# A change to a kernel

A Trainium2 kernel in raw Bass. Each change is traced through the code before it is run; then its result is given, and at the end why.

## The inputs

From the reference program:

~~~python
D_MODEL = 1024
BATCH = 1
SEQ = 1024
DEPTH = 1
DEC_BATCH = 8
DEC_SEQ = 8
PAST_LEN = 1024
PAGE_SIZE = 128
MIX_WIDTH = D_MODEL
LRU_WIDTH = MIX_WIDTH // 2
LRU_BLOCKS = 8
LRU_BLOCK = LRU_WIDTH // LRU_BLOCKS
CONV_WIDTH = 4
LRU_C = 8.0
ATTN_HEADS = 8
HEAD_DIM = (MIX_WIDTH - LRU_WIDTH) // ATTN_HEADS
KV_HEADS = 2
GROUP = ATTN_HEADS // KV_HEADS
WINDOW = 128
ROPE_THETA = 10000.0
N_MEM = 256
X_HEADS = 4
X_HEAD_DIM = D_MODEL // X_HEADS
D_FF = 2816
EPS = 1e-6
Q_WIDTH = ATTN_HEADS * HEAD_DIM
KV_WIDTH = KV_HEADS * HEAD_DIM
IN_COLS = 2 * LRU_WIDTH + Q_WIDTH + 2 * KV_WIDTH
kernel_name = 'hymba_rglru_swa_macaron_memxattn_step'
~~~

The reference program's inputs, by name, type and shape:

~~~text
x_prompt: float32 [1, 1024, 1024]
x_sample: float32 [8, 8, 1024]
mem_prompt: float32 [1, 256, 1024]
cache_mem_k: float32 [1, 8, 256, 4, 256]
cache_mem_v: float32 [1, 8, 256, 4, 256]
cache_swa_k: float32 [1, 8, 128, 2, 64]
cache_swa_v: float32 [1, 8, 128, 2, 64]
state_conv: float32 [1, 8, 3, 512]
state_lru_h: float32 [1, 8, 512]
g_ffn1: float32 [1, 1024]
w1_gate: float32 [1, 1024, 2816]
w1_up: float32 [1, 1024, 2816]
w1_down: float32 [1, 2816, 1024]
g_mix: float32 [1, 1024]
w_in: float32 [1, 1024, 1792]
conv_w: float32 [1, 4, 512]
conv_b: float32 [1, 512]
w_a: float32 [1, 8, 64, 64]
b_a: float32 [1, 512]
w_i: float32 [1, 8, 64, 64]
b_i: float32 [1, 512]
lam: float32 [1, 512]
sink: float32 [1, 8]
g_lru_out: float32 [1, 512]
g_attn_out: float32 [1, 512]
w_out: float32 [1, 1024, 1024]
g_xattn: float32 [1, 1024]
g_mem: float32 [1, 1024]
w_cq: float32 [1, 1024, 1024]
w_ck: float32 [1, 1024, 1024]
w_cv: float32 [1, 1024, 1024]
w_co: float32 [1, 1024, 1024]
g_ffn2: float32 [1, 1024]
w2_gate: float32 [1, 1024, 2816]
w2_up: float32 [1, 1024, 2816]
w2_down: float32 [1, 2816, 1024]
g_final: float32 [1024]
~~~

## The kernel

This version passes the check below. Parts that the changes do not touch are left out, as marked.

~~~python
from contextlib import ExitStack
import numpy as np
import concourse.bass as bass
from concourse import mybir
F32 = mybir.dt.float32
F32R = mybir.dt.float32r
ALU = mybir.AluOpType
ACT = mybir.ActivationFunctionType
AX_X = mybir.AxisListType.X
P = 128
D = 1024
KT = D // P
SEQ = 1024
NS, LS = 8, 8
TS = NS * LS
T = TS + SEQ
FF = 2816
FT = FF // P
FI = FT // 2
LRU = 512
LT = LRU // P
HD = 64
NH = 8
WIN = 128
NB = SEQ // WIN
KVH = 2
GRP = NH // KVH
NM = 256
XH = 4
XD = D // XH
EPS = 1e-6
IN_T = (2 * LRU + NH * HD + 2 * KVH * HD) // P
NEG = -1.0e30
CH = [(0, 288), (288, 512), (800, 288)]
# ... lines 35 to 40 stand in the diff
TH = T // 2
TQ = T // 4
assert TQ * 4 == T and TQ <= 512
STEPS = 7
W_SLOT = (4, 5, 2, 3, 0, 1, 6)
BANKS = (0, 1, 0, 2, 1, 3, 2)
OPENS = (True, True, False, True, False, True, False)
EVICTS = 6
U2, C11, U3, C22, C21, C12 = range(1, EVICTS + 1)
QUADS = 2 * (FI - 1)
DOWN = ((0, 8), (8, 18), (18, 22))
DOWN_ORDER = (1, 0, 2)
SLICES = [(g, ci, DOWN_ORDER[ci], k) for g in range(2) for ci in range(NC) for k in range(*DOWN[g])]
LAST_SLICES = [(c, k) for c in range(NC) for k in range(*DOWN[2])]
N_SL = len(SLICES)
MADE = [0, 1]
for _i in range(N_SL):
    MADE += [_i + 2] if _i + 2 < N_SL else []
    MADE += [N_SL + _i - 40] if 40 <= _i < 52 else []
POS = {v: n for n, v in enumerate(MADE)}
MADE_BY = [sum(1 for v in MADE if v <= min(_i + 2, N_SL - 1) or N_SL <= v <= N_SL + _i - 40) for _i in range(N_SL)]
SWAPS = 4
QK = GRP + 1
HALF_HEADS = NH // 2
def row_pieces(c):
    o, n = CH[c]
    spans = [(NB, 0, TS)] + [(b, TS + b * WIN, WIN) for b in range(NB)]
    pieces = []
    for col, at_, w in spans:
        lo, hi = max(at_, o), min(at_ + w, o + n)
        if lo < hi:
            pieces.append((col, lo - at_, hi - lo, lo - o))
    return pieces
DOWN_BANKS = (6, 7, 0, 3, 1, 4, 2, 5)
COLS = {}
_n = 0
for _name, _w in [("g_ffn1", KT), ("g_mix", KT), ("g_xattn", KT), ("g_ffn2", KT), ("g_mem", KT), ("g_final", KT),
                  ("g_cat", KT), ("conv_w", 4 * LT), ("conv_b", LT), ("b_a", LT),
                  ("b_i", LT), ("lam", LT), ("sink", NH), ("sink_s", 4), ("h0", LT * NS), ("hist", LT * NS * 3)]:
    COLS[_name] = (_n, _w)
    _n += _w
NCST = _n
SM_CP, SM_CS, SM_HP, SM_HS = 0, LT * 3, LT * 3 + LT * NS * 3, LT * 3 + LT * NS * 3 + LT
NSM = SM_HS + LT * NS
PAIR_IN, PAIR_KV, PAIR_OUT, PAIR_CQ, PAIR_CO, PAIRS = 0, 7, 15, 19, 23, 27
GROUPS = [(PAIR_IN, PAIR_KV, 0, NC), (PAIR_KV, PAIR_OUT, 7 * NC, 0), (PAIR_OUT, PAIRS, 7 * NC, NC)]
# ... lines 87 to 91 left out
NORMS = ("ffn1", "mix", "mem", "lru", "xattn", "ffn2", "final")
_SQUARES = {"ffn1": NC * KT, "lru": 2 * LT, "mem": 1, "final": NC * KT}
SQ0 = {k: sum(_SQUARES.get(j, 2 * KT) for j in NORMS[:n]) for n, k in enumerate(NORMS)}
SUM0 = {k: sum(1 if j == "mem" else NC for j in NORMS[:n]) for n, k in enumerate(NORMS)}
SPLIT0 = {k: n * NC * KT for n, k in enumerate(("ffn1", "mix", "cat", "xattn", "co", "ffn2"))}
# ... lines 97 to 121 left out
    def __init__(self, eng, sem, base=0):
        self.eng, self.sem, self.base, self.n = eng, sem, base, 0
# ... lines 124 to 129 left out
def build(nc, t_in, t_out):
    ctx = ExitStack()
    with ctx:
        def sem(name):
            return ctx.enter_context(nc.semaphore(name))
# ... lines 135 to 140 left out
        ROW = 4 * T
# ... lines 142 to 174 left out
        t2_hi, t2_lo = (at(f"t2_{h}", [P, KH, TH], P0 + i * 2 * ROW, F32R) for i, h in enumerate(("hi", "lo")))
        t1_hi, t1_lo = (at(f"t1_{h}", [P, KH, TH], P0 + (4 + i * 2) * ROW, F32R) for i, h in enumerate(("hi", "lo")))
        t4_hi, t4_lo = (at(f"t4_{h}", [P, KH, TH], P0 + (8 + i * 2) * ROW, F32R) for i, h in enumerate(("hi", "lo")))
# ... lines 178 to 201 left out
        mix = at("mix", [P, IN_T, T], P0)
# ... lines 203 to 220 left out
        bd = at("bd", [P, LT, 2, P], P0 + M_V * ROW)
        mem_kT = at("mem_kT", [P, KT, NM], P0 + M_G * ROW)
        mem_v = at("mem_v", [P, 2, D], P0 + M_G * ROW + 8192)
        mem_sq = at("mem_sq", [P, KT, NM], P0 + M_Q * ROW)
        mem_raw = at("mem_raw", [P, KT, NM], P0 + (M_Q + 2) * ROW)
# ... lines 226 to 262 left out
        kx_hi = at("kx_hi", [P, 2, KT, P], P0 + M_K * ROW, F32R)
        kx_lo = at("kx_lo", [P, 2, KT, P], P0 + M_K * ROW + 8192, F32R)
        assert P0 + M_K * ROW + 16384 <= ACC0
        cat_lo = at("cat_lo", [P, LT, T], P0 + M_U * ROW, F32R)
# ... lines 267 to 281 left out
        y_s = here("y_s", [P, NM])
        ck_T = [at("ck_T0", [P, KT, NM], ACC0), here("ck_T1", [P, KT, NM])]
        cv_n = [here(f"cv_n{s}", [P, 2, D]) for s in range(2)]
        y = at("y", [P, KT, T], A0)
        y_id = at("y_id", [P, P], A0 + KT * ROW)
        eps = lrup[:, 0, 0:1]
        rms_col = [lrup[:, 1 + c, :] for c in range(NC)]
        ps = ctx.enter_context(nc.psum_tensor("ps", [P, 8, 512], F32))
        def c_(name, j=0, n=1):
            o, w = COLS[name]
            return cst[:, o + j:o + j + n]
        cst_in = sem("cst_in")
        bd_in = sem("bd_in")
        x_in = [sem(f"x_in{c}") for c in range(NC)]
        ones_set = sem("ones_set")
        dve_own = sem("dve_own")
        act_hi_done, act_lo_done = sem("act_hi_done"), sem("act_lo_done")
        memn_hi_done, memn_lo_done = sem("memn_hi_done"), sem("memn_lo_done")
        sq_done, sq_used = sem("sq_done"), sem("sq_used")
        ssq_mm, ssq_ev = sem("ssq_mm"), sem("ssq_ev")
        rms_done, rstd_done = sem("rms_done"), sem("rstd_done")
        F_TOTAL = dict(gu_in=32, gu1_in=32, raw_in0=16 * (FI - 1), raw_in1=16 * (FI - 1), cv_a=4, cv_hi=2, cv_lo=2,
                       gate_mm=2 * NC, gate_ev=2 * NC, gate_n=NC, up_mm=2 * NC, up_ev=2 * NC, silu=2 * NC + 4 * (FI - 1),
                       hid_f=2 * NC + 4 * (FI - 1), hid_out=32 * FI, xg=KT, t_sum=8, t_hi=8, t_lo=8,
                       w_sum=4 * QUADS, w_hi=STEPS * QUADS, w_lo=STEPS * QUADS, quad_mm=STEPS * QUADS,
                       quad_ev=EVICTS * QUADS, p1_kept=QUADS, scaled=3 * QUADS // 2, up_own=3 * QUADS // 2,
                       dn_in0=16 * 12, dn_in1=16 * 10, dn_hi=FT, dn_lo=FT, hr_in0=16 * 33, hr_in1=16 * 33,
                       hs_hi=N_SL + 12, hs_lo=N_SL + 12, hs_mm=N_SL - 2 * NC, dn_mm=3 * NC * KT, dn_ev=3 * NC * KT,
                       x_again=16 * KT)
        shared = {k: sem(f"ffn_{k}") for k in F_TOTAL}
        ffn = {"ffn1": {"n": 0, **shared}, "ffn2": {"n": 1, **shared}}
        def upto(f, name, v):
            return v + f["n"] * F_TOTAL[name]
        def slice_used(f, i):
            g, ci, c, k = SLICES[i]
            a, b = DOWN[g]
            if k == b - 1:
                return f["dn_mm"], upto(f, "dn_mm", (g * NC + ci + 1) * KT)
            return f["hs_mm"], upto(f, "hs_mm", i - (g * NC + ci) + 1)
        w_in = [sem(f"w_in{s}") for s in range(2)]
        w_split = [sem(f"w_split{s}") for s in range(2)]
        w_mm = [sem(f"w_mm{s}") for s in range(2)]
        w_pool = sem("w_pool")
        STAGES = ("in", "out", "cq", "co")
        g_ev = {k: sem(f"{k}_ev") for k in STAGES}
        conv_done = sem("conv_done")
# ... lines 328 to 333 stand in the diff
        lru_a = sem("lru_a")
        lru_h = sem("lru_h")
        lru_q = sem("lru_q")
        lru_s = sem("lru_s")
        lru_y = sem("lru_y")
        lru_normed, mem_normed, attn_normed = sem("lru_normed"), sem("mem_normed"), sem("attn_normed")
        swa_tab = sem("swa_tab")
        rope_tab = sem("rope_tab")
        swap_in = [sem(f"swap_in{i}") for i in range(SWAPS)]
        swap_s_in = sem("swap_s_in")
        kw_hi_made = sem("kw_hi_made")
        asq_mm, s_sq, attn_root, attn_inv, attn_row = (
            sem("asq_mm"), sem("s_sq"), sem("attn_root"), sem("attn_inv"), sem("attn_row"))
        rope_done = sem("rope_done")
        sc_mm, sc_taken = sem("sc_mm"), sem("sc_taken")
        nmax_done, exp_done, p_done = sem("nmax_done"), sem("exp_done"), sem("p_done")
        pt_mm, pt_ev = sem("pt_mm"), sem("pt_ev")
        vt_mm, vt_ev = sem("vt_mm"), sem("vt_ev")
        pv_mm, o_ev = sem("pv_mm"), sem("o_ev")
        mem_mm, kv_ev = sem("mem_mm"), sem("kv_ev")
        swa_own = sem("swa_own")
        mem_in = sem("mem_in")
        x_kept = sem("x_kept")
        x_back = [sem(f"x_back{m}") for m in range(KT)]
        kvc_in = sem("kvc_in")
        s_mm, s_rope, s_nmax, s_exp, s_p = (
            sem("s_mm"), sem("s_rope"), sem("s_nmax"), sem("s_exp"), sem("s_p"))
        s_taken, s_pt_ev, s_o_ev = sem("s_taken"), sem("s_pt_ev"), sem("s_o_ev")
        x_tab = sem("x_tab")
        ck_in = [sem(f"ck_in{s}") for s in range(2)]
        cv_in = [sem(f"cv_in{s}") for s in range(2)]
        xq_st = sem("xq_st")
        x_sc_mm, x_nmax, x_exp, x_p = sem("x_sc_mm"), sem("x_nmax"), sem("x_exp"), sem("x_p")
        x_turned = sem("x_turned")
        x_pt_mm, x_pt_ev, xp_ev = sem("x_pt_mm"), sem("x_pt_ev"), sem("xp_ev")
        y_mm, y_ev = sem("y_mm"), sem("y_ev")
        x_pv_mm, x_o_ev, x_own = sem("x_pv_mm"), sem("x_o_ev"), sem("x_own")
        y_done, y_tab, eps_set, row_mm = sem("y_done"), sem("y_tab"), sem("eps_set"), sem("row_mm")
        stored = sem("stored")
        block = ctx.enter_context(nc.Block())
        def pair_src(s, p):
            return t_in["w_plain"][s, p, :, :, :]
        @block.sync
        def _(sp):
            def load_first(f, w, m, done):
                for i in range(2):
# ... lines 380 to 453 left out
            for c, (o, n) in enumerate(CH):
# ... lines 455 to 468 left out
            sp.dma_start(bd[:, :, :, :], t_in["bd"]).then_inc(bd_in, 16)
            load_pairs(3, PAIR_KV)
            def load_swap(b):
                cols = slice(b * WIN + TS, (b + 1) * WIN + TS) if b < NB else slice(0, TS)
                to, done = (swap[b % SWAPS], swap_in[b % SWAPS]) if b < NB else (swap_s, swap_s_in)
                half = HD // 2
                for r in range(P // half):
                    sp.dma_start(to[r * half:(r + 1) * half, :, :],
                                 mix[(r ^ 1) * half:((r ^ 1) + 1) * half, M_Q:M_Q + QK, cols]).then_inc(done, 16)
# ... lines 478 to 504 left out
            for m in range(KT):
# ... lines 506 to 508 left out
                sp.dma_start(x[:, m, :], t_in["x_keep"][:, m, :]).then_inc(x_back[m], 16)
# ... lines 510 to 542 left out
            for c, (o, n) in enumerate(CH):
# ... lines 544 to 548 left out
        def _(pool):
            def split_short(raw, hi, lo, steps, last, both=True):
                one = ones[:, :].unsqueeze(1).to_broadcast([P, SHORT, P])
                for k in range(0, KT, SHORT):
                    r = slice(k, k + SHORT)
# ... lines 554 to 557 left out
            def split_first(f):
# ... lines 559 to 561 left out
                for i, k in enumerate(("gate0", "up0")):
# ... lines 563 to 582 left out
            def lru_scale(ct):
                if ct == 0:
                    pool.wait_ge(rstd_done, SUM0["lru"] + NC)
                for q in range(4):
                    r = slice(q * T // 4, (q + 1) * T // 4)
                    ins = pool.tensor_tensor(mix[:, M_U + ct, r], mix[:, M_U + ct, r], lru_rstd[:, r], ALU.mult)
# ... lines 589 to 621 left out
            for c, (o, n) in enumerate(CH):
# ... lines 623 to 635 left out
        def _(pe):
            def three(out, pairs, first, last, goes_on=False):
                ins = None
                for n, (wh, wl, ah, al) in enumerate(pairs):
# ... lines 640 to 740 left out
            def down(f):
                for i, (g, ci, c, k) in enumerate(SLICES):
# ... lines 743 to 768 left out
            def down_end(f):
                pe.wait_ge(f["dn_lo"], upto(f, "dn_lo", FT))
                for n_ in range(KT * NC):
                    c, m = divmod(n_, KT)
                    bank = DOWN_BANKS[n_ % 8]
                    if n_ < 8:
                        pe.wait_ge(f["dn_ev"], upto(f, "dn_ev", (2 * NC - 1) * KT + bank + 1))
                    else:
                        pe.wait_ge(f["dn_ev"], upto(f, "dn_ev", 2 * NC * KT + n_ - 8 + 1))
                    down_part(f, c, m, bank)
            def down_last(f):
                def sum_final(c):
# ... lines 781 to 791 left out
                    for k in range(COLUMNS[c]):
                        for n, (src, at_) in enumerate(parts):
# ... lines 794 to 810 left out
                for n_ in range(KT * NC):
                    c, m = divmod(n_, KT)
                    bank = LAST_BANKS[n_ % 6]
                    if n_ < 6:
                        pe.wait_ge(f["dn_ev"], upto(f, "dn_ev", (2 * NC - 1) * KT + bank + 1))
                    else:
                        pe.wait_ge(f["dn_ev"], upto(f, "dn_ev", 2 * NC * KT + n_ - 6 + 1))
# ... lines 818 to 820 left out
                            pe.wait_ge(f["dn_ev"], upto(f, "dn_ev", 2 * NC * KT))
                        sum_final(c - 1)
                    if c and m == 4:
                        row_final(c - 1)
                sum_final(NC - 1)
                row_final(NC - 1)
            def ffn_layer(f, key, before, after, last):
                conventional(f, key, before, after)
                quad(f, Quad(0))
                quad(f, Quad(1))
                with pe.Fori(1, QUADS // 2 - 1) as i:
                    quad(f, Quad(0, i))
                    quad(f, Quad(1, i))
                quad(f, Quad(QUADS - 2))
                quad(f, Quad(QUADS - 1))
                down(f)
                last(f)
            def tile(stage, p, s, n0, feed=None, after=lambda c: None, between=lambda c: None):
                pe.wait_ge(w_split[s], p + 1)
                for c, (o, n) in enumerate(CH):
                    pe.wait_ge(g_ev[stage], n0 + c + 1)
                    ins = product(ps[:, 3 * s + c, 0:n], w_hi[s], w_lo[s], c, feed, between)
                    ins.then_inc(w_mm[s], 1)
                    after(c)
            def sum_within(key, c):
                for j in ((0, 1), (2,), ())[c]:
                    sum_chunk(key, CH, j, 2 * KT)
            def plain(stage, pair0, pairs, feed, norm=None):
                tile(stage, pair0, 0, 0, feed=feed)
                tile(stage, pair0, 1, NC, after=lambda c: sum_within(norm, c) if norm else None)
                with pe.Fori(1, pairs) as i:
                    for s in range(2):
                        tile(stage, i + pair0, s, i * (2 * NC) + s * NC)
            pe.wait_ge(ones_set, 1)
            def sum_ffn1(c):
                if c == 1:
                    sum_chunk("ffn1", CH, 0, KT)
                if c == 2:
                    sum_chunk("ffn1", CH, 1, 2 * KT)
                    sum_chunk("ffn1", CH, 2, 3 * KT)
            ffn_layer(ffn["ffn1"], "ffn1", lambda c: None, sum_ffn1, down_end)
            def lru_gates(ct, c):
                if c == 0:
                    pe.wait_ge(conv_back, ct + 1)
                    if ct == 0:
# ... lines 866 to 877 stand in the diff
                    scores(0)
            tile("in", 0, 0, 0, feed="mix")
            tile("in", 0, 1, NC, after=lambda c: sum_within("mix", c))
            for m in range(2, IN_T - 1):
                if m == 3:
                    pe.wait_ge(ssq_ev, SUM0["mix"] + NC)
                    sum_squares("mem", [(0, NM)], 1, mem_sq[:, 0, :])
                if m in GATE_TILES:
                    tile("in", m // 2, m % 2, m * NC, after=lambda c: lru_gates(GATE_TILES[m], c))
                else:
                    tile("in", m // 2, m % 2, m * NC)
            pe.wait_ge(lru_ev, 2 * NC * LT)
            sum_squares("lru", CH, 2 * LT)
            def scores(b):
                pe.wait_ge(rope_done, b + 1)
                pe.wait_ge(sc_taken, b + 1)
                for j in range(NH):
                    g, kv = divmod(j, KVH)
                    h = kv * GRP + g
                    r = slice(kv * HD, kv * HD + HD)
                    ins = pe.matmul(ps[:, h // 2, (h % 2) * 256:(h % 2) * 256 + 256], qk_r[r, b % 2, g, :],
                                    qk_r[r, :, GRP, :], start=True, stop=True)
                ins.then_inc(sc_mm, 1)
            def turn_v(b):
                pe.wait_ge(kv_ev, b * 2 + 3)
                pe.wait_ge(vt_ev, b)
                pe.transpose(ps[:, 7, WIN:2 * WIN], mix[:, M_V, TS + b * WIN:TS + (b + 1) * WIN],
                             ident[:, :]).then_inc(vt_mm, 1)
            def turn_p(b, s, kv):
                pe.wait_ge(p_done, b * 2 + kv + 1)
                pe.wait_ge(pt_ev, b * 2 + kv + 1)
                for g in range(GRP):
                    for half in range(2):
                        ins = pe.transpose(ps[:, 4 + half, g * WIN:(g + 1) * WIN],
                                           scored(b)[:, kv * GRP + g, half * WIN:(half + 1) * WIN], ident[:, :])
                ins.then_inc(pt_mm, 1)
            def weigh(b):
                pe.wait_ge(pt_ev, b * 2 + 3)
                pe.wait_ge(vt_ev, b + 1)
                pe.wait_ge(o_ev, b + 1)
                for half in range(2):
                    for kv in range(KVH):
                        ins = pe.matmul(ps[kv * HD:(kv + 1) * HD, 6, :], v_n[half][:, kv * HD:(kv + 1) * HD],
                                        p_T[:, half, kv * GRP:(kv + 1) * GRP, :], start=(half == 0), stop=(half == 1))
                ins.then_inc(pv_mm, 1)
            def memory_tile(p, j):
# ... lines 924 to 931 left out
                for k in range(KT):
# ... lines 933 to 935 left out
                    else:
                        r = slice(j * P, (j + 1) * P)
# ... lines 938 to 959 left out
            def sample_values():
                pe.wait_ge(pt_ev, 3)
                for b in range(NS):
                    pe.transpose(ps[0:LS, 4 + b // 4, (b % 4) * P:(b % 4 + 1) * P],
                                 mix[:, M_V, b * LS:(b + 1) * LS], ident[:, :]).then_inc(s_mm, 1)
            def sample_scores():
# ... lines 966 to 968 left out
                for b in range(NS):
                    for kv in range(KVH):
                        r = slice(kv * HD, kv * HD + HD)
                        q = qs_r[r, b, :, :]
                        rows, at_ = slice(32 * (b % 4), 32 * (b % 4) + 32), (b // 4) * 256
                        pe.matmul(ps[rows, 4 + kv, at_:at_ + WIN], q, kc_T[r, b, :], start=True, stop=True)
                        ins = pe.matmul(ps[rows, 4 + kv, at_ + WIN:at_ + WIN + LS], q,
# ... lines 976 to 984 left out
            def sample_weigh():
                pe.wait_ge(s_pt_ev, 3)
                pe.wait_ge(pt_ev, 11)
                for h in range(2):
                    for kv in range(KVH):
                        r, cols = slice(kv * HD, kv * HD + HD), slice(h * P + kv * HD, h * P + kv * HD + HD)
                        for j in range(4):
                            q = slice(32 * j, 32 * j + 32)
                            pe.matmul(ps[q, 4, cols], pcs_T[:, kv * 2 + h, q], v_c[:, h * 4 + j, r], start=True, stop=False)
                        for j in range(4):
                            q = slice(32 * j, 32 * j + 32)
# ... lines 996 to 1068 left out
            pe.wait_ge(memn_lo_done, 1)
# ... lines 1070 to 1091 left out
            def out_pair(i, hi, lo):
                for s in range(2):
                    pe.wait_ge(w_split[s], i + (PAIR_OUT + 1))
                    for c, (o, n) in enumerate(CH):
# ... lines 1096 to 1190 left out
        def _(act):
# ... lines 1192 to 1194 left out
            def square(key, m, src, ready):
                ready(m)
                for h, (o, n) in enumerate(HALVES):
# ... lines 1198 to 1231 left out
            def gained(f, gain, rows):
                for k in rows:
                    act.activation(x[:, k, :], x[:, k, :], ACT.Copy, scale=c_(gain, k)).then_inc(f["xg"], 1)
            def moving_hi(f, hi, rows, cols):
                for a in range(0, KH, 2):
                    act.activation(hi(a), x[:, rows + a:rows + a + 2, cols:cols + TH], ACT.Copy).then_inc(f["t_hi"], 1)
# ... lines 1238 to 1332 left out
                def end(j):
                    if j == 2:
                        down_hi(f, 0)
                    if j == 4:
                        hidden_hi(f, 0)
                        hidden_hi(f, 1)
                    if j == 5:
                        down_hi(f, 1)
                    if j == 6:
                        down_hi(f, 2)
                quad(f, Quad(QUADS - 1), 1, prepare=False, end=end)
                for i in range(N_SL):
                    if i + 2 < N_SL:
                        hidden_hi(f, i + 2)
                    for k in range(3, FT):
                        if down_made_at(k) == i:
                            down_hi(f, k)
                    if 40 <= i < 52:
                        hidden_hi(f, N_SL + i - 40)
            def lru_parameters():
                act.wait_ge(lru_sp, 1)
                act.activation(lrup[:, 2, :], lrup[:, 2, :], ACT.Exp, scale=-1.0).then_inc(lru_sp, 1)
            def x_tile(k):
                return x[:, k, :]
            act.wait_ge(cst_in, 16)
            for c in range(NC):
                act.wait_ge(x_in[c], 16)
                hi_parts("ffn1", x_tile, "g_ffn1", chunks=[c])
            conv_hi(ffn["ffn1"], "gate1")
            for c in range(NC):
                chunk_squares(c)
            rms("ffn1")
            act.wait_ge(act_lo_done, SPLIT0["ffn1"] + NC * KT)
            ffn_layer(ffn["ffn1"], "g_ffn1")
            lru_parameters()
            hi_parts("mix", x_tile, "g_mix",
                     ready=lambda c: act.wait_ge(ffn["ffn1"]["dn_ev"], 2 * NC * KT + KT * (c + 1)))
            squares("mix", KT, x_tile, lambda m: None)
            rms("mix")
            act.wait_ge(mem_in, 16)
            act.activation(mem_sq[:, :, :], mem_raw[:, :, :], ACT.Square).then_inc(sq_done, 1)
            rms("mem", [(0, NM)], of=mem_rstd)
            act.wait_ge(mem_normed, 1)
            act.wait_ge(x_kept, 16)
            act.activation(memn_hi[:, :, :], mem_raw[:, :, :], ACT.Copy).then_inc(memn_hi_done, 1)
# ... lines 1378 to 1383 stand in the diff
                o, n = CH[c]
                for w, (gate, bias) in enumerate(((t_a[ct % 2], "b_a"), (t_b[ct % 2], "b_i"))):
                    act.wait_ge(lru_mm, ct * 2 * NC + 2 * c + w + 1)
                    act.activation(gate[:, o:o + n], ps[:, 6 + w, 0:n], ACT.Sigmoid, bias=c_(bias, ct))\
                       .then_inc(lru_ev, 1)
            def decay(ct):
                act.wait_ge(lru_ev, (ct + 1) * 2 * NC - 1)
                act.activation(t_conv[ct % 2][:, :], t_a[ct % 2][:, :], ACT.Tanh, scale=lrup[:, 6, ct:ct + 1])\
                   .then_inc(lru_th, 1)
                act.activation(t_a[ct % 2][:, :], t_a[ct % 2][:, :], ACT.Exp, scale=lrup[:, 7, ct:ct + 1])\
                   .then_inc(lru_a, 1)
            def input_scale(ct):
                act.wait_ge(lru_q, ct + 1)
                act.activation(t_conv[ct % 2][:, :], t_conv[ct % 2][:, :], ACT.Sqrt).then_inc(lru_s, 1)
            conv_copy(0)
            for c in range(NC):
                gates(0, c)
            conv_copy(1)
            decay(0)
            conv_copy(2)
            input_scale(0)
            for c in range(NC):
                gates(1, c)
            conv_copy(3)
            decay(1)
            gates(2, 0)
            gates(2, 1)
            input_scale(1)
            gates(2, 2)
            decay(2)
            gates(3, 0)
            act.wait_ge(g_ev["in"], 6 + 8 * NC)
            act.activation(mix[:, M_G:M_G + LT, :], mix[:, M_G:M_G + LT, :], ACT.Gelu_apprx_tanh)\
               .then_inc(gate_gelu, 1)
            gates(3, 1)
            gates(3, 2)
            input_scale(2)
            decay(3)
            input_scale(3)
            act.wait_ge(lru_y, LT)
            act.dma_start(t_out["small"], small[:, :]).then_inc(stored, 16)
            squares("lru", LT, lambda m: mix[:, M_U + m, :], lambda m: None)
            rms("lru", of=lru_rstd)
            def exps(b, s):
                act.wait_ge(nmax_done, b + 1)
                for h in range(NH):
# ... lines 1430 to 1440 left out
            def take_result(b):
# ... lines 1442 to 1444 left out
                act.activation(mix[:, M_Q:M_Q + GRP, TS + b * WIN:TS + (b + 1) * WIN],
# ... lines 1446 to 1448 left out
            def lru_hi(ct):
                act.activation(act_hi[:, ct, :], mix[:, M_U + ct, :], ACT.Copy, scale=c_("g_cat", ct))\
# ... lines 1451 to 1461 left out
            def turned(b, kv):
                act.wait_ge(pt_mm, b * 2 + kv + 1)
                act.activation(p_T[:, :, kv * GRP:(kv + 1) * GRP, :], ps[:, 4:6, :], ACT.Copy).then_inc(pt_ev, 1)
            def block_step(b):
                s = b % 2
                turned(b, 0)
# ... lines 1468 to 1475 left out
                turned(b, 1)
# ... lines 1477 to 1494 left out
                if b == 6:
                    lru_hi(3)
                    act.wait_ge(s_o_ev, 1)
                    act.activation(sq_s[:, 0:GRP, :], mix[:, M_Q:M_Q + GRP, 0:TS], ACT.Square).then_inc(s_sq, 1)
# ... lines 1499 to 1527 left out
            def cat_tile(k):
                return mix[:, M_U + k, :] if k < LT else mix[:, M_Q + k - LT, :]
# ... lines 1530 to 1534 left out
            for c, (o, n) in enumerate(CH):
# ... lines 1536 to 1607 left out
            for c, (o, n) in enumerate(CH):
# ... lines 1609 to 1618 left out
        def _(dve):
# ... lines 1620 to 1622 left out
            def add_square(key, m):
                for h, (o, n) in enumerate(HALVES):
# ... lines 1625 to 1689 left out
            def moving_sum(f, rows, cols, rows_a, cols_a, rows_b, cols_b):
                for a in range(0, KH, 2):
                    dve.tensor_tensor(x[:, rows + a:rows + a + 2, cols:cols + TH],
# ... lines 1693 to 1695 left out
            def moving_lo(f, n, hi, lo, rows, cols):
                for a in range(0, KH, 2):
                    dve.wait_ge(f["t_hi"], upto(f, "t_hi", n + a // 2 + 1))
                    dve.tensor_tensor(lo(a), x[:, rows + a:rows + a + 2, cols:cols + TH], hi(a).bitcast(F32),
# ... lines 1700 to 1806 left out
            def down_takes(f):
                for i, (g, ci, c, k) in enumerate(SLICES):
# ... lines 1809 to 1937 left out
            for c in range(NC):
# ... lines 1939 to 1943 left out
                lo_parts("mix", x_tile, "g_mix", [c])
            for m in range(KT):
                add_square("mix", m)
            mean_squares("mix", D)
            inverse_rms("mix", then=lambda c: scaled_take("in", 0, 0, mix[:, 0, :], [c]))
            def take_in(m, chunks=range(NC)):
                scaled_take("in", m % 2, m // 2, mix[:, m, :], chunks)
            take_in(1)
            for i, n in enumerate((4, 2, 1)):
# ... lines 1953 to 1968 left out
            dve.tensor_tensor(memn_lo[:, :, :], mem_raw[:, :, :], memn_hi[:, :, :].bitcast(F32), ALU.subtract)\
               .then_inc(memn_lo_done, 1)
            own.base, own.n = own.base + own.n, 0
            dve.wait_ge(g_ev["in"], 6 + 4 * NC)
            def convolve(ct):
                u = mix[:, M_U + ct, :]
# ... lines 1975 to 1978 left out
                if ct:
                    dve.wait_ge(conv_back, ct)
# ... lines 1981 to 1985 left out
                for d in (1, 2, 3):
# ... lines 1987 to 1989 left out
                    for n_, (to, src) in enumerate(parts):
                        ins = dve.scalar_tensor_tensor(out=to, in0=src, scalar=w, in1=to, op0=ALU.mult, op1=ALU.add)
                        if d == 3 and n_ == 2:
# ... lines 1993 to 1995 left out
            def lru_gated(ct):
                u, ta, tb, tc = mix[:, M_U + ct, :], t_a[ct % 2], t_b[ct % 2], t_conv[ct % 2]
                dve.wait_ge(lru_ev, (ct + 1) * 2 * NC)
# ... lines 1999 to 2004 left out
            def lru_scan(ct):
                u, ta, tb, tc = mix[:, M_U + ct, :], t_a[ct % 2], t_b[ct % 2], t_conv[ct % 2]
# ... lines 2007 to 2016 left out
            def lru_times_gate(ct):
                u, g = mix[:, M_U + ct, :], mix[:, M_G + ct, :]
# ... lines 2019 to 2053 left out
            def rope(b, s, steps):
                cos, sin = rope_cos[:, blk(b)], rope_sin[:, blk(b)]
                steps.mark(dve.tensor_tensor(qk_r[:, s, :, :], mix[:, M_Q:M_Q + QK, blk(b)], over(cos, QK, WIN),
# ... lines 2057 to 2070 left out
            def probabilities(b, s, steps):
                for half in range(2):
                    h = slice(half * HALF_HEADS, (half + 1) * HALF_HEADS)
# ... lines 2074 to 2087 left out
            def sample_rope(steps):
# ... lines 2089 to 2091 left out
                dve.tensor_tensor(qs_r[:, :, :, :].rearrange("p b g t -> p g b t"),
                                  mix[:, M_Q:M_Q + GRP, 0:TS].rearrange("p g (b t) -> p g b t", b=NS),
                                  cos.rearrange("p (b t) -> p b t", b=NS).unsqueeze(1)
                                  .to_broadcast([P, GRP, NS, LS]), ALU.mult)
                steps.done(dve.tensor_tensor(ks_r[:, :], mix[:, M_K, 0:TS], cos, ALU.mult))
# ... lines 2097 to 2117 left out
            def sample_result():
                dve.wait_ge(s_mm, NS + 4)
                dve.tensor_copy(mix[:, M_Q:M_Q + GRP, 0:TS].rearrange("p g (b t) -> p g b t", b=NS),
                                ps[:, 4, 0:256].rearrange("p (b g t) -> p g b t", b=NS, g=GRP)).then_inc(s_o_ev, 1)
            def cat_tile(k):
                return mix[:, M_U + k, :] if k < LT else mix[:, M_Q + k - LT, :]
# ... lines 2124 to 2162 left out
                o, n = CH[c]
                dve.wait_ge(rms_done, SUM0["lru"] + c + 1)
                dve.reciprocal(lru_rstd[:, o:o + n], lru_rstd[:, o:o + n]).then_inc(rstd_done, 1)
            steps.done(dve.tensor_scalar(st8[:, 7, :], c_("sink", 0, NH), HD ** 0.5, None, ALU.mult))
            set_sink(0, steps)
            lru_inverse(0)
            dve.wait_ge(rope_tab, 48)
            dve.wait_ge(g_ev["in"], 6 + 13 * NC)
            rope(0, 0, steps)
            take_in(13, [0])
            lru_inverse(1)
            take_in(13, [1])
            dve.wait_ge(swa_tab, 16)
            add_mask(0, 0, masks[:, 0, :])
            maxima(0, 0, steps)
            take_in(13, [2])
            steps.done(dve.memset(v_n[1][:, :], 0.0))
            set_sink(1, steps)
            rope(1, 1, steps)
            lru_inverse(2)
            take_memory(0, 1)
            probabilities(0, 0, steps)
            for b in range(NB):
                block_step(b)
            dve.sem_inc(g_ev["out"], 6)
            dve.wait_ge(attn_root, 1)
            steps.done(dve.reciprocal(attn_rms[:, 0:NB], attn_rms[:, 0:NB]))
            dve.reciprocal(attn_rms[0:TS, NB:NB + 1], attn_rms[0:TS, NB:NB + 1]).then_inc(attn_inv, 1)
            dve.wait_ge(stored, 16 * 7)
            for c, (o, n) in enumerate(CH):
                dve.wait_ge(attn_row, c + 1)
                for ct in range(LT):
                    ins = dve.tensor_tensor(mix[:, M_Q + ct, o:o + n], mix[:, M_Q + ct, o:o + n],
                                            ps[:, 6 + c % 2, 0:n], ALU.mult)
                ins.then_inc(attn_normed, 1)
                for k in range(LT, KT):
                    dve.wait_ge(act_hi_done, SPLIT0["cat"] + NC * LT + c * LT + (k - LT) + 1)
                    dve.scalar_tensor_tensor(out=act_lo[:, k, o:o + n], in0=cat_tile(k)[:, o:o + n],
                                             scalar=c_("g_cat", k), in1=act_hi[:, k, o:o + n].bitcast(F32),
                                             op0=ALU.mult, op1=ALU.subtract).then_inc(act_lo_done, 1)
            def plain_residual(stage, pair0, key, gain, free, last):
                def take(m, p, s, c):
                    to = x[:, m, :] if isinstance(m, int) else x[:, bass.ds(m, 1), :].squeeze(1)
                    o, n = CH[c]
                    dve.wait_ge(w_mm[s], slot_groups(stage, p, c))
                    dve.tensor_tensor(to[:, o:o + n], ps[:, 3 * s + c, 0:n], to[:, o:o + n], ALU.add)\
                       .then_inc(g_ev[stage], 1)
                def whole(m, p, s):
                    if stage == "out":
                        dve.wait_ge(x_back[m], 16)
                    for c in range(NC):
                        take(m, p, s, c)
                    add_square(key, m)
                for s in range(2):
                    whole(s, pair0, s)
                if stage == "out":
                    for i in range(1, KT // 2 - 1):
                        for s in range(2):
                            whole(i * 2 + s, i + pair0, s)
                else:
                    with dve.Fori(1, KT // 2 - 1) as i:
                        for s in range(2):
                            whole(i * 2 + s, i + pair0, s)
                whole(KT - 2, KT // 2 - 1 + pair0, 0)
                free(0)
                if stage == "out":
                    dve.wait_ge(x_back[KT - 1], 16)
                for c in range(NC):
                    take(KT - 1, KT // 2 - 1 + pair0, 1, c)
                    dve.wait_ge(g_ev[stage], 6 + (KT - 1) * NC + c + 1)
                    if c == NC - 1:
                        free(1)
                        add_square(key, KT - 1)
                        last()
                    lo_parts(key, x_tile, gain, [c])
            def cq_free(s):
                dve.wait_ge(g_ev["out"], 6 + (KT - 1 + s) * NC)
                dve.sem_inc(g_ev["cq"], 3)
            plain_residual("out", PAIR_OUT, "xattn", "g_xattn", cq_free, lambda: None)
            mean_squares("xattn", D)
            inverse_rms("xattn", then=lambda c: scaled_take("cq", 0, PAIR_CQ, xq[:, 0, :], [c]))
            scaled_take("cq", 1, PAIR_CQ, xq[:, 1, :])
            with dve.Fori(1, KT // 2 - 1) as i:
                for s in range(2):
                    scaled_take("cq", s, i + PAIR_CQ, xq[:, bass.ds(i * 2 + s, 1), :].squeeze(1))
            scaled_take("cq", 0, PAIR_CO - 1, xq[:, KT - 2, :])
            def last_queries(c):
                scaled_take("cq", 1, PAIR_CO - 1, xq[:, KT - 1, :], [c])
                dve.wait_ge(g_ev["cq"], 6 + NC * (KT - 1) + c + 1)
            def xcol(b):
                return bass.ds(b * P + TS, P)
            def x_stage(b):
                dve.tensor_copy(qs_b[:, :, :], xq[:, :, bass.ds(b * LS, 32)])
                dve.tensor_copy(xq_b[:, :, :], xq[:, :, xcol(b)]).then_inc(xq_st, 1)
            def x_soft(b, s, steps):
                dve.wait_ge(x_sc_mm, b + 1)
                steps.mark(dve.tensor_reduce(xst[:, s, 0, :], ps[:, 0:2, :].rearrange("p a (h w) -> p (a h) w", w=NM),
                                             AX_X, ALU.max))
                steps.done(dve.tensor_reduce(yst[:, 4 * s:4 * s + 1], ps[:, 2, 0:NM], AX_X, ALU.max))
# ... lines 2262 to 2310 left out
            def last_take(m, c):
                o, n = CH[c]
                f, n_ = ffn["ffn2"], c * KT + m
                dve.wait_ge(f["dn_mm"], upto(f, "dn_mm", 2 * NC * KT + n_ + 1))
                dve.scalar_tensor_tensor(out=x[:, m, o:o + n], in0=ps[:, LAST_BANKS[n_ % 6], 0:n], scalar=0.5,
# ... lines 2316 to 2339 left out
    "y": (P, KT, T), "mem_k": (P, KT, NM), "mem_v": (P, 2, D), "k_prompt": (P, WIN), "v_prompt": (P, KVH * HD),
    "k_sample": (P, NS, WIN), "v_sample": (WIN, NS, KVH * HD), "small": (P, NSM),
}
def tables():
    half = HD // 2
    inv = (10000.0 ** (-np.arange(half) / half)).astype(np.float32)
    pos = np.concatenate([np.tile(1024 + np.arange(LS), NS), np.arange(SEQ)]).astype(np.float32)
    ang = np.tile(inv, P // half)[:, None] * pos[None, :]
    sign = np.where(np.arange(P) % HD < half, -1.0, 1.0).astype(np.float32)
    i, j = np.arange(WIN)[:, None], np.arange(2 * WIN)[None, :]
    band = np.where((j > i) & (j <= i + WIN), 0.0, NEG).astype(np.float32)
    even = np.concatenate([band[:, WIN:], band[:, :WIN]], axis=1)
    start = np.where(j < WIN, even, np.float32(NEG))
    masks = np.stack([start, even, band], axis=1)
    tok, key = (np.arange(P) % LS)[:, None], np.arange(WIN + LS)[None, :]
    mask_s = np.where((key > tok) & (key <= tok + WIN), 0.0, NEG).astype(np.float32)
    return {"cos": np.cos(ang).astype(np.float32), "sin": np.sin(ang).astype(np.float32) * sign[:, None],
            "ident": np.eye(P, dtype=np.float32), "masks": np.ascontiguousarray(masks), "mask_s": mask_s}
def kernel(**inputs):
    import concourse.bacc as bacc
    from concourse.bass_utils import run_bass_kernel_spmd
    a = {k: np.asarray(v) for k, v in inputs.items()}
    def per_tile(v):
        return v.reshape(-1, P).T
    def lhs_tiles(w):
        k, m = w.shape
        return w.reshape(k // P, P, m // P, P).transpose(2, 1, 0, 3)
    heads = [kv * GRP + g for g in range(GRP) for kv in range(KVH)]
    perm = np.concatenate([np.arange(h * HD, (h + 1) * HD) for h in heads])
    w_in = a["w_in"][0]
    q0 = 2 * LRU
    w_in = np.concatenate([w_in[:, :q0], w_in[:, q0:q0 + NH * HD][:, perm], w_in[:, q0 + NH * HD:]], axis=1)
    w_out = np.concatenate([a["w_out"][0][:LRU], a["w_out"][0][LRU:][perm]], axis=0)
    kv_tiles = np.stack([lhs_tiles(a[w][0]).reshape(KT // 2, 2, P, KT, P) for w in ("w_ck", "w_cv")], axis=1)
    kv_tiles = kv_tiles.reshape(2 * KT, P, KT, P)
    plain = np.concatenate([lhs_tiles(w_in), kv_tiles, lhs_tiles(w_out), lhs_tiles(a["w_cq"][0]),
                            lhs_tiles(a["w_co"][0])])
    plain = plain.reshape(PAIRS, 2, P, KT, P).transpose(1, 0, 2, 3, 4)
    def ffn_weights(n):
        pairs = [lhs_tiles(a[f"w{n}_{k}"][0]).reshape(FI, 2, P, KT, P).transpose(0, 2, 1, 3, 4) for k in ("gate", "up")]
        return np.stack(pairs, axis=1).reshape(2 * FI, P, 2, KT, P)
    tokens = np.concatenate([a["x_sample"].reshape(TS, D), a["x_prompt"][0]])
    def feature_major(v):
        return v.T.reshape(-1, P, v.shape[0]).transpose(1, 0, 2)
    bd = np.zeros((P, LT, 2, P), np.float32)
    nb = LRU // 8
# ... lines 2386 to 2392 stand in the diff
        **{g: per_tile(a[g][0]) for g in ("g_ffn1", "g_mix", "g_xattn", "g_ffn2", "g_mem", "conv_b",
                                          "b_a", "b_i", "lam")},
        "g_cat": per_tile(np.concatenate([a["g_lru_out"][0], a["g_attn_out"][0][perm]])),
        "g_final": per_tile(a["g_final"]),
        "conv_w": np.concatenate([per_tile(a["conv_w"][0, j]) for j in range(4)], axis=1),
        "sink": np.tile(sink, (P, 1)),
        "sink_s": sink_s,
        "h0": a["state_lru_h"][0].T.reshape(LT, P, NS).transpose(1, 0, 2).reshape(P, LT * NS),
        "hist": a["state_conv"][0].transpose(2, 0, 1).reshape(LT, P, NS, 3).transpose(1, 0, 2, 3)
        .reshape(P, LT * NS * 3),
    }
    host = {
        "x": feature_major(tokens),
        "cst": np.concatenate([parts[k] for k in COLS], axis=1),
        "w_gu1": ffn_weights(1), "w_gu2": ffn_weights(2), "w_dn1": a["w1_down"][0].reshape(FT, P, D),
        "w_dn2": a["w2_down"][0].reshape(FT, P, D), "w_plain": plain, "bd": bd,
        "mem": feature_major(a["mem_prompt"][0]),
        "kc": a["cache_swa_k"][0].transpose(2, 3, 0, 1).reshape(P, NS, WIN),
        "vc": a["cache_swa_v"][0].transpose(1, 0, 2, 3).reshape(WIN, NS, KVH * HD),
        "ck": a["cache_mem_k"][0].reshape(NS, NM, KT, P).transpose(0, 3, 2, 1),
        "cv": a["cache_mem_v"][0].reshape(NS, 2, P, D).transpose(0, 2, 1, 3),
        **tables(),
    }
    host = {k: np.ascontiguousarray(v) for k, v in host.items()}
    nc = bacc.Bacc("TRN2", target_bir_lowering=False, num_devices=1)
    t_in = {k: nc.dram_tensor(f"in_{k}", v.shape, F32, kind="ExternalInput").ap() for k, v in host.items()}
    t_out = {k: nc.dram_tensor(f"out_{k}", s, F32, kind="ExternalOutput").ap() for k, s in _OUTS.items()}
    t_in["hid"] = nc.dram_tensor("hid", (FT, P, T), F32, kind="Internal").ap()
    t_in["x_keep"] = nc.dram_tensor("x_keep", (P, KT, T), F32, kind="Internal").ap()
    build(nc, t_in, t_out)
    r = run_bass_kernel_spmd(nc, [{f"in_{k}": v for k, v in host.items()}], core_ids=[0]).results[0]
    o = {k: r[f"out_{k}"] for k in _OUTS}
    y = o["y"].transpose(2, 1, 0).reshape(T, D)
    small = o["small"]
    conv_p = small[:, SM_CP:SM_CS].reshape(P, LT, 3).transpose(2, 1, 0).reshape(1, 1, 3, LRU)
    conv_s = small[:, SM_CS:SM_HP].reshape(P, LT, NS, 3).transpose(2, 3, 1, 0).reshape(1, NS, 3, LRU)
    h_p = small[:, SM_HP:SM_HS].T.reshape(1, 1, LRU)
    h_s = small[:, SM_HS:].reshape(P, LT, NS).transpose(2, 1, 0).reshape(1, NS, LRU)
    return (
        y[TS:].reshape(1, SEQ, D), y[:TS].reshape(NS, LS, D),
        o["mem_k"].transpose(2, 1, 0).reshape(1, 1, NM, XH, XD),
        o["mem_v"].transpose(1, 0, 2).reshape(1, 1, NM, XH, XD),
        o["k_prompt"].T.reshape(1, 1, WIN, KVH, HD), o["v_prompt"].reshape(1, 1, WIN, KVH, HD),
        conv_p, h_p,
        o["k_sample"].transpose(1, 2, 0).reshape(1, NS, WIN, KVH, HD),
# ... lines 2438 to 2440 left out
~~~

## The check

Each version is built for the chip and then run in the instruction-level simulator with its race detector on. The run must end, and the outputs must be finite and agree with the reference within bounds. A version can fail by a data race, a semaphore race, a deadlock, NaN or inf, wrong values, a read of memory that it has not written, or a refusal by the build. The simulator fills memory that was never written with NaN and refuses most reads of bytes that still belong to an earlier tile. The race detector takes semaphore waits and drains, with what follows from them, as order. Queue order serves between TensorE's matmuls and transposes, except in the row-tile case below; on another engine it does not order a compute instruction's write after an earlier compute instruction's read, whatever the distance. It also counts as data races, when nothing orders them, two engines on one PSUM bank and 32-partition quadrant, reads included; two matmuls from different row tiles of one tiling mode into one bank and quadrant; and two Pool instructions in which different Q7 cores both read or both write the same 16 partitions, the cores being counted from each operand's start partition. A wait on an engine's compute instruction covers its earlier compute instructions. Most reads of SBUF or PSUM bytes last written under another tensor's name are refused, padding included.

## Change 1, to the kernel above

~~~diff
--- before.py
+++ after.py
@@ -35,6 +35,7 @@
 NC = len(CH)
 HALVES = [(0, T // 2), (T // 2, T // 2)]
 M_U, M_G, M_Q, M_K, M_V = 0, 4, 8, 12, 13
+TURNED = {1: M_Q + 2, 2: M_Q + 3, 3: M_K}
 GATE_TILES = {5: 0, 7: 1, 8: 2, 9: 3}
 SHORT = 2
 KH = KT // 2
@@ -328,6 +329,7 @@
         conv_back = sem("conv_back")
         gate_gelu = sem("gate_gelu")
         lru_sp = sem("lru_sp")
+        halves_in = sem("halves_in")
         lru_mm = sem("lru_mm")
         lru_ev = sem("lru_ev")
         lru_th = sem("lru_th")
@@ -866,12 +868,23 @@
                         pe.wait_ge(bd_in, 16)
                         pe.wait_ge(ssq_ev, SUM0["mem"] + 1)
                 o, n = CH[c]
-                for w in range(2):
-                    n_ = ct * 2 * NC + 2 * c + w
-                    if n_ >= 2:
-                        pe.wait_ge(lru_ev, n_ - 1)
-                    pe.matmul(ps[:, 6 + w, 0:n], bd[:, ct, w, :], mix[:, M_U + ct, o:o + n],
-                              start=True, stop=True).then_inc(lru_mm, 1)
+                if ct == 0:
+                    for w in range(2):
+                        n_ = ct * 2 * NC + 2 * c + w
+                        if n_ >= 2:
+                            pe.wait_ge(lru_ev, n_ - 1)
+                        pe.matmul(ps[:, 6 + w, 0:n], bd[:, ct, w, :], mix[:, M_U + ct, o:o + n],
+                                  start=True, stop=True).then_inc(lru_mm, 1)
+                    return
+                if c == 0:
+                    pe.wait_ge(halves_in, 32 * ct)
+                pe.wait_ge(lru_ev, ct * 2 * NC + 2 * c)
+                for w, turned in enumerate((mix[:, M_U + ct, :], mix[:, TURNED[ct], :])):
+                    for j in range(2):
+                        out, rows = slice(j * 64, j * 64 + 64), slice((j ^ w) * 64, (j ^ w) * 64 + 64)
+                        ins = pe.matmul(ps[out, 6 + w, 0:n], bd[rows, ct, w, out], turned[rows, o:o + n],
+                                        start=True, stop=True)
+                    ins.then_inc(lru_mm, 1)
             def scores_first(c):
                 if c == 1:
                     pe.wait_ge(g_ev["in"], 6 + 13 * NC + 1)
@@ -1378,6 +1391,12 @@
             def conv_copy(ct):
                 act.wait_ge(conv_done, ct + 1)
                 act.activation(mix[:, M_U + ct, :], conv[:, :], ACT.Copy).then_inc(conv_back, 1)
+                if ct:
+                    act.wait_ge(conv_back, ct + 1)
+                    act.wait_ge(memn_lo_done, 1)
+                    for j in range(2):
+                        act.dma_start(mix[j * 64:j * 64 + 64, TURNED[ct], :],
+                                      mix[(1 - j) * 64:(1 - j) * 64 + 64, M_U + ct, :]).then_inc(halves_in, 16)
             def gates(ct, c):
                 if ct >= 2 and c == 0:
                     act.wait_ge(lru_h, ct - 1)
@@ -2386,7 +2405,7 @@
     for g in range(8):
         r = slice((g % 2) * nb, (g % 2 + 1) * nb)
         bd[r, g // 2, 0, r] = a["w_a"][0, g]
-        bd[r, g // 2, 1, r] = a["w_i"][0, g]
+        bd[r if g < 2 else slice(P - r.stop, P - r.start), g // 2, 1, r] = a["w_i"][0, g]
     sink = a["sink"][0]
     sink_s = np.repeat(np.tile(np.repeat(sink.reshape(KVH, GRP).T, LS, axis=0), (4, 1)), 2, axis=1)
     parts = {
~~~

### Trace

1. The diff, hunk by hunk.
 - `TURNED = {1: M_Q + 2, 2: M_Q + 3, 3: M_K}` names mix tiles 10, 11 and 12.
 - A new semaphore `halves_in`.
 - `lru_gates`: ct 0 keeps its K=128 matmuls. For ct 1 to 3 each gate becomes two 64x64 matmuls into banks 6 and 7, with waits on `halves_in` and `lru_ev`.
 - `conv_copy`: for ct 1 to 3, waits on `conv_back` and `memn_lo_done`, then two ACT-queue DMAs that copy swapped halves of tile `M_U + ct` into `TURNED[ct]`, each adding 16 to `halves_in`.
 - Host `bd`: for g >= 2 the w=1 block moves to the opposite row half.

2. Are the values right? For w=0, j=0, rows 0:64 and out 0:64 use `bd` block g even, unmoved. For w=1, j=0, rows are 64:128 of `TURNED`, which hold u[0:64]. The host puts g even (r = 0:64) at `slice(P - 64, P - 0)` = 64:128, columns 0:64. For j=1, rows 0:64 hold u[64:128], and g odd sits at rows 0:64, columns 64:128. The arithmetic agrees, and g = 0, 1 (ct 0) stay unmoved for the full matmul.

3. Do row tiles collide in PSUM? In bank 6, row tile 0 writes partitions 0:64 and row tile 64 writes 64:128. In bank 7 it is the reverse. Over ct 1 to 3 each bank and quadrant has a single row tile, so the hazard between row tiles that the Trainium skill describes for one bank does not arise among these. Output starts of 0 and 64 and widths up to 512 fp32 fit one bank.

4. Is a PSUM bank rewritten before ACT has read it? New wait: `lru_ev >= ct*2*NC + 2*c`. At ct=1, c=0 it is 6, all of ct 0. At ct=2, c=1 it is 14, and at ct=3, c=2 it is 22: every earlier sigmoid has ended. `lru_mm` still rises once per w, on the j=1 matmul. The skill says matmuls complete in program order, so the j=0 write is covered when ACT waits for `ct * 2 * NC + 2 * c + w + 1`.

5. Does the stricter wait deadlock? The old w=1 matmul waited for n_-1 = ct*6 + 2c, the same number. Moving it ahead of w=0 asks only for gates of earlier chunks, which need no matmul of this chunk. The `halves_in` wait at ct=1 needs `conv_copy(1)`, placed on ACT after `gates(0, *)`, and those need only ct 0 matmuls. `memn_lo_done` is raised by DVE before `convolve` starts. No cycle shows.

6. Are tiles 10 to 12 free? `mem_raw` starts at `P0 + (M_Q + 2) * ROW` and takes 8192 bytes, within tiles 10 and 11 (2 x 4352). Its printed last reader on DVE is the `memn_lo` subtract, closed by `act.wait_ge(memn_lo_done, 1)`; ACT's own read feeds that subtract. `take_in(10)` and later ones overwrite the tiles only after PE tile 10, behind the tile 9 gates, so PE reads come first. The placements in lines 203 to 220 and the earlier users of tile 12 are left out. PE reads under the name `mix`, which the DMA also writes.

7. Is the DMA source ready? `conv_copy` raises `conv_back` on the copy and then waits `conv_back >= ct + 1`, so the DMA reads finished data.

8. Does `halves_in` identify which copy landed? Increments: ct 1 gives two DMAs, total 32; ct 2 reaches 64; ct 3 reaches 96. PE waits 32, 64, 96. ACT order is `conv_copy(0)`, `gates(0, *)`, `conv_copy(1)`, `decay(0)`, `conv_copy(2)`, `input_scale(0)`, `gates(1, *)`. Thus the two ct 2 DMAs are issued before ACT waits for any ct 1 matmul. If the ct 1 DMAs are still in flight, `wait_ge(halves_in, 32)` can be met by a mix, for example 16 from one ct 1 half and 16 from a ct 2 half, or by partial counts of all four. The skill warns of this: two DMAs in flight on one semaphore let the later one's early engine increments fill the earlier one's count, and completion is not FIFO per issuing engine.

9. Does another wait order the ct 1 landing before the ct 2 issue? ACT never waits on `halves_in`. `conv_copy(2)` waits `conv_done >= 3`, from DVE's `convolve(2)`, whose visible wait is `conv_back >= 2`; that is raised by ACT's copy, not by the DMA. `memn_lo_done` was long met. The remaining route would be DVE having taken something PE produced after its 32-wait.
 - PE's wait sits in `after(0)` of tile 7, so only chunks 1 and 2 of tile 7 would carry it.
 - Chunk 2 lies behind the c=1 gates, which need ACT's `gates(1, 0)`, itself behind `conv_copy(2)`; that route would be a cycle.
 - Only a take of tile 7 chunk 1 placed ahead of `convolve(2)` could order it. Lines 2019 to 2053 are left out, so this cannot be excluded; no printed line gives it.

10. The next trip: `conv_copy(3)` stands before `gates(2, 0)` on ACT, and PE waits for 64 in `after(0)` of tile 8. ACT's `gates(1, *)` prove only that PE passed the 32-wait. The ct 3 DMAs may therefore add to `halves_in` while ct 2's are in flight, and the 64-wait has the same ambiguity. The final wait, 96, equals the full total and is sound.

11. Weighing. Layout, values, banks, tile reuse and progress close on the printed lines. The shared `halves_in` does not: the waits for 32 and 64 can be met by increments of later DMAs. A stale or half-written `TURNED` read by PE would be the data-race consequence, but the ambiguous wait is its cause and comes first. The forecast is a semaphore race at the ct 1 wait for 32, against ct 2's copies.

Verdict before the run: it fails with a semaphore race (chance of passing: 10 in 100).

### Result

The version failed with a semaphore race.

~~~text
SemaphoreRace: PE (I-5367) waits for semaphore $171 halves_in >= 32, which can be met by Activation (I-12593) (incremented it to 16), Activation (I-12594) (incremented it to 32) and also by Activation (I-12602) (incremented it to 48), Activation (I-12603) (incremented it to 64): on hardware the wait may pass after either.
~~~

## Trying a fix

Steps 8 and 10 found this: I-12593 and I-12594 are the ct 1 copies counted by PE's 32, I-12602 and I-12603 those of ct 2. The ct 2 and ct 3 copies must follow the previous landing, so ACT has to wait before issuing them; that spends no further semaphore.

~~~diff
--- before.py
+++ after.py
@@ -1395,4 +1395,5 @@
                     act.wait_ge(conv_back, ct + 1)
                     act.wait_ge(memn_lo_done, 1)
+                    act.wait_ge(halves_in, 32 * (ct - 1))
                     for j in range(2):
                         act.dma_start(mix[j * 64:j * 64 + 64, TURNED[ct], :],
~~~

ACT now waits for 0, 32 and 64 before the copies of ct 1, 2 and 3, so each pair's increments come after all that the earlier PE wait counted. The waits need only DMAs already issued, so no cycle arises, and no total changes. The remaining risk is a hidden data race on tiles 10 to 12, whose users in left-out lines are unseen; the printed order speaks for a pass. Chance of passing: 83 in 100.

The patched version passed the check.

The run confirms that the patched version passes the whole check, but it was not run on a chip. The patch cures the fault: the copies of ct 2 and ct 3 are issued only after the earlier total. It gives up the overlap of successive pairs and holds ACT's later work behind those landings. "ACT has to wait" is too strong: one semaphore per ct would also serve.

## Why change 1 failed

The deciding rule comes from the message, and the Trainium skill's DMA page gives its ground: a DMA's engines post their increments separately, and completion is not FIFO per issuing engine. A wait for an intermediate total is sound only if later increments come after it or after those it counted. Before the change these matmuls needed no DMA of swapped halves; `conv_back`, raised by ACT's copy, covered their `mix` input. On a chip, stale `TURNED` rows could be read.

The trace in hindsight. Step 8 decided it. The result settles step 9's doubt over the left-out lines: nothing ordered the ct 1 landing before the ct 2 increments. Step 10's second ambiguity, the wait for 64 against ct 3, has the same form, but the message does not report it, and left-out DVE lines could order it; in the patched version ACT's own wait for 64 closes it. Step 6's left-out placements gave no reported fault, and the patched version passed with the same tiles.

To carry over. When DMAs of successive loop trips share one semaphore, look for what orders the next trip's increments after the wait for the earlier total, or after the increments which that wait counts; without either, a wait for an intermediate multiple does not show which DMA landed.
